# A change to a kernel

A Trainium2 kernel in raw Bass. Each change is traced through the code before it is run; then its result is given, and at the end why.

## The inputs

From the reference program:

~~~python
D_MODEL = 1024
BATCH = 1
SEQ = 512
DEPTH = 1
DEC_BATCH = 8
DEC_SEQ = 8
PAST_LEN = 1024
PAGE_SIZE = 128
N_META = 16
HEAD_DIM = 64
N_HEADS = D_MODEL // 128
N_KV = N_HEADS // 4
Q_PER_KV = N_HEADS // N_KV
WINDOW = 128
ATT_BLOCK = 128
GLA_HEADS = 4
GLA_DK = D_MODEL // 2
GLA_DV = D_MODEL
GLA_HK = GLA_DK // GLA_HEADS
GLA_HV = GLA_DV // GLA_HEADS
GLA_RANK = 16
GLA_TAU = 16.0
GLA_CHUNK = 64
N_GROUPS = 4
EXP_PER_GROUP = 8
N_EXPERTS = N_GROUPS * EXP_PER_GROUP
TOP_K = 2
D_EXPERT = D_MODEL // 4
DN_ALPHA = (2.0 * DEPTH) ** 0.25
DN_BETA = (8.0 * DEPTH) ** -0.25
EPS = 1e-5
IN_WIDTHS = (N_HEADS * HEAD_DIM, N_KV * HEAD_DIM, N_KV * HEAD_DIM, GLA_DK, GLA_DK, GLA_DV, GLA_RANK, GLA_DV, 2 * D_MODEL)
kernel_name = "hybrid_swa_gla_hmoe_decoder_step"
~~~

The reference program's inputs, by name, type and shape:

~~~text
x_prompt: float32 [1, 512, 1024]
x_sample: float32 [8, 8, 1024]
state_swa_k: float32 [1, 8, 128, 2, 64]
state_swa_v: float32 [1, 8, 128, 2, 64]
state_gla: float32 [1, 8, 4, 128, 256]
meta_tokens: float32 [16, 1024]
ln_emb_g: float32 [1024]
ln_emb_b: float32 [1024]
w_in: float32 [1, 1024, 5904]
b_gate: float32 [1, 2048]
attn_sink: float32 [1, 8]
w_alpha2: float32 [1, 16, 512]
b_alpha: float32 [1, 512]
gla_norm_g: float32 [1, 1024]
w_attn_br: float32 [1, 512, 1024]
w_gla_br: float32 [1, 1024, 1024]
w_out: float32 [1, 1024, 1024]
ln1_g: float32 [1, 1024]
ln1_b: float32 [1, 1024]
w_router_group: float32 [1, 1024, 4]
b_router_group: float32 [1, 4]
w_router_expert: float32 [1, 1024, 32]
b_router_expert: float32 [1, 32]
w_exp_gate: float32 [1, 32, 1024, 256]
w_exp_up: float32 [1, 32, 1024, 256]
w_exp_down: float32 [1, 32, 256, 1024]
ln2_g: float32 [1, 1024]
ln2_b: float32 [1, 1024]
~~~

## The kernel

This version passes the check below. Parts that the changes do not touch are left out, as marked.

~~~python
import concourse.bass as bass
from concourse import mybir
from contextlib import ExitStack
P = 128
D = 1024
KC = D // P
SEQ, NB_S, T_S, N_META = 512, 8, 8, 16
NS = NB_S * T_S
TQ = SEQ + NS
T = TQ + N_META
TILES = 5
# ... lines 12 to 17 stand in the diff
CH = 64
NCH = SEQ // CH
RANK = 16
N_EXP, N_GRP, EPG, F = 32, 4, 8, 256
EPS = 1e-5
ALPHA = 2.0 ** 0.25
C_Q, C_K, C_V, C_GQ, C_GK, C_GV, C_GA, C_GR, C_GATE = 0, 512, 640, 768, 1280, 1792, 2816, 2832, 3856
MAX_PAIRS = 33
# ... lines 26 to 32 stand in the diff
RING = 4
SLOT = KC * 256
PLACE = [0, 1, 2, 4, 3, 5]
OUT_PLACE = [0, 1, 2, 3]
CONST = {}
# ... lines 38 to 41 left out
    CONST[_n] = (_at, _w)
    _at += _w
CONST_W = _at
# ... lines 45 to 49 left out
VEC_W = _at
UNITS = [("p", j, pair) for j in range(4) for pair in range(4)] + [("s", bg, kv) for bg in range(2) for kv in range(2)]
BETWEEN = [(x, i) for x in (2, 3) for i in range(TILES)]
SU_ORDER = (0, 2, 1, 3)
def beside_states(g):
# ... lines 55 to 69 stand in the diff
    o += [(("v", i), "V") for i in range(TILES)]
    o += [(("gq", g, x), "V") for g in range(GH) for x in range(2)]
    o += [(("gk", g, x), "V") for g in range(GH) for x in range(2)]
    o += [(("gv", 0, i), "V") for i in range(TILES)]
    o += [(("ktok", 0), "V"), (("ktok", 1), "V")]
# ... lines 75 to 120 left out
def layout():
    at = {}
# ... lines 123 to 126 left out
        at[n] = top
        top += -(-w * 4 // 32) * 32
    at["end"] = top
    def inside(base, items):
        x = at[base]
        for n, w in items:
            at[n] = x
            x += -(-w * 4 // 32) * 32
        return x
# ... lines 136 to 152 left out
    at["wd0"], at["wd1"], at["wd2"] = mid + 2 * GU, mid + 2 * GU + DN, mid + 4 * GU - DN
    at["wgu2"] = mid + 2 * GU + 2 * DN
    at["wd2"] = at["wgu2"] + GU
    assert at["wd2"] + DN <= at["yaT"]
    at["wgu3"], at["wd3"], at["wd4"] = at["ring"], at["ring"] + GU, at["ring"] + GU + DN
# ... lines 158 to 171 stand in the diff
    ALU, ACT, AX = mybir.AluOpType, mybir.ActivationFunctionType, mybir.AxisListType
    ORDER = job_order()
    INDEX = {k: n for n, (k, _) in enumerate(ORDER)}
    DRAINER = dict(ORDER)
# ... lines 176 to 180 left out
    LAST_USE = weight_chunks()
    CHUNKS = [n for n, _ in LAST_USE]
    AT = layout()
    ctx = ExitStack()
    with ctx:
        arena_base = -(-nc.sbuf_base // 32) * 32
        ctx.enter_context(nc.sbuf_tensor("arena", [P, AT["end"] // 4], f32))
# ... lines 188 to 201 left out
        def sem(name):
            return ctx.enter_context(nc.semaphore(name))
        const = sb("const", [P, CONST_W])
# ... lines 205 to 209 left out
        ident, tri, ones = cst("ident"), cst("tri"), cst("ones")
        bias = cst("bias").rearrange("p (h k c) -> p h k c", h=4, k=2)
        sbias = cst("sbias").rearrange("p (k c) -> p k c", k=2)
# ... lines 213 to 215 left out
        ring = sb("ring", [P, RING + 2, SLOT])
        hx = sb("osb", [P, KC, T])
        ring_r = rounded("ring", [P, RING + 2, SLOT])
# ... lines 219 to 230 left out
        qT, kT, v, vm = sb("qT", [P, 4, SEQ]), sb("kT", [P, T]), sb("v", [P, TILES, P]), sb("vm", [P, P])
# ... lines 232 to 241 left out
        h1 = sb("h1", [P, TILES, D])
# ... lines 243 to 250 left out
        wgu = [[sb(f"wgu{2 * n + a}", [P, 2, KC, F]) for a in range(2)] for n in range(NSLOT)]
        wd = [[sb(f"wd{2 * n + a}", [P, 2, D]) for a in range(2)] for n in range(NSLOT)]
        Xg, XT, Yt = sb("Xg", [P, NX, D]), sb("XT", [P, KC, P]), sb("Yt", [P, NY, D])
        sil, act_, aT = sb("sil", [P, F]), sb("act", [P, F]), sb("aT", [P, 2, P])
        rowhot, onepair = sb("rowhot", [P, 10, P]), sb("onepair", [P, 10, 3, COLS])
        tbi = ctx.enter_context(nc.sbuf_tensor("tbi", [P, 4, COLS], i32))
        tbw = ctx.enter_context(nc.sbuf_tensor("tbw", [P, COLS], f32))
        w2 = ctx.enter_context(nc.sbuf_tensor("w2", [RANK, GH * HK], f32))
        Pv, Ut = [sb(f"Pv{n}", [P, D]) for n in range(NP)], sb("Ut", [P, D])
        z_stat = small[:, 204:212]
        lst = ctx.enter_context(nc.sbuf_tensor("lst", [1, 132], i32))
        idx = ctx.enter_context(nc.sbuf_tensor("idx", [P, 4, 2], i32))
# ... lines 263 to 279 left out
        def bank(key):
            return psum[INDEX[key] % NBANK]
        h_d = nc.dram_tensor("h_spill", [TILES * P, D], f32, kind="Internal").ap()
        h1_d = nc.dram_tensor("h1_rows", [TQ, D], f32, kind="Internal").ap()
        y_d = nc.dram_tensor("first_rows", [TQ, D], f32, kind="Internal").ap()
        w2_in = sem("w2_in")
# ... lines 286 to 291 stand in the diff
        ln_in = sem("ln_in")
        wchunk = [sem(f"wchunk{n}") for n in range(RING)]
        psum_full = sem("psum_full")
        act_drained = sem("act_drained")
# ... lines 296 to 303 left out
        h_split = sem("h_split")
        h_split2 = sem("h_split2")
# ... lines 306 to 339 left out
        h1_stored = sem("h1_stored")
# ... lines 341 to 343 left out
        h1_normal = sem("h1_normal")
        pool_held = sem("pool_held")
        hot_ready = sem("hot_ready")
        tb_ready = sem("tb_ready")
# ... lines 348 to 353 stand in the diff
        gathered = [sem(f"gathered{n}") for n in range(NX)]
        y_sent = [sem(f"y_sent{n}") for n in range(NY)]
        idx_ready = sem("idx_ready")
        x_scaled, dn_half = sem("x_scaled"), sem("dn_half")
# ... lines 358 to 364 left out
        prev_in = [sem(f"prev_in{n}") for n in range(NP)]
# ... lines 366 to 371 left out
        def wait_inputs(eng):
            for i in range(TILES):
                eng.wait_ge(x_in[i], 32 if i == TILES - 1 else 16)
        def wait_full(eng, key):
            eng.wait_ge(psum_full, INDEX[key] + 1)
        def chunk_parts(n):
            slot = ring[:, PLACE[CHUNKS.index(n) % RING], :]
            w_in = A["w_in"][0].rearrange("(k p) n -> p k n", p=P)
            place = slot.rearrange("p (k n) -> p k n", n=256)
# ... lines 381 to 387 stand in the diff
            cols = {"kv": C_K, "gq": C_GQ, "gk": C_GK, "gv": C_GV, "gatesA": C_GATE, "gatesB": C_GATE + D}
            name = n if n == "kv" else n[:-1]
            if name == "gr":
                return place, [(place[:, :, P * i:P * i + P], w_in[:, :, C_GR + P * (y + 4 * i):C_GR + P * (y + 4 * i) + P])
# ... lines 392 to 394 left out
            if name == "brB":
                return place, [(place, A["w_gla_br"][0].rearrange("(k p) n -> p k n", p=P)[:, :, x:x + 256])]
            wa = A["w_attn_br"][0].rearrange("(v t p) n -> v p t n", v=2, p=HD)
            return place[:, 0:4, :], [(place[HD * kv:HD * kv + HD, 0:4, :], wa[kv][:, :, x:x + 256]) for kv in range(2)]
        def chunk(n):
# ... lines 400 to 411 stand in the diff
        def use(g, n):
            return (g % n, g // n) if isinstance(g, int) else (FIXED % n, g + (FIXED // n - FIXED))
        def x_place(g):
            return (g % NX, g // NX) if isinstance(g, int) else (FIXED % NX, g + (FIXED // NX - FIXED))
# ... lines 416 to 419 left out
        def wait_previous(eng, g):
            n, k = prev_place(g)
            eng.wait_ge(prev_in[n], k * 16)
# ... lines 423 to 426 left out
        def wo_parts(x, kc):
            at, i, c = OUT_PLACE[2 * x + kc // 4], kc // 4, slice(kc % 4 * 512, kc % 4 * 512 + 512)
            return wo_hi[x][:, i, c], ring_r[:, at, c]
        def wait_chunk(eng, n):
            c = CHUNKS.index(n)
            total = sum(len(chunk_parts(m)[1]) for k, m in enumerate(CHUNKS[:c + 1]) if k % RING == c % RING)
            eng.wait_ge(wchunk[c % RING], 16 * total)
        @block.sync
        def _(sp):
            def wo_half_in(x):
                w = A["w_out"][0].rearrange("(k p) n -> p k n", p=P)[:, :, 512 * x:512 * x + 512]
                for i in range(2):
                    sp.dma_start(wo_places[x][i].rearrange("p (k n) -> p k n", n=512), w[:, 4 * i:4 * i + 4, :])\
                      .then_inc(wo_in[x], 16)
            sp.dma_start(const[:, 0:384], A["const"][:, 0:384]).then_inc(const_in, 16)
# ... lines 442 to 449 stand in the diff
                for place, src in chunk_parts(n)[1]:
                    sp.dma_start(place, src).then_inc(wchunk[c % RING], 16)
                if n == "q1":
                    sp.dma_start(const[:, 384:CONST_W], A["const"][:, 384:CONST_W]).then_inc(tables_in, 16)
            wait_full(sp, ("gB", 7, 1))
# ... lines 455 to 464 stand in the diff
            def expert(g, a):
                return slice(g + 16 * a, g + 16 * a + 1)
            wait_full(sp, ("bB", 7, 1))
            sp.wait_ge(h_back, 16 * TILES)
            gate_up_in(expert(0, 0), 0, 0)
            wait_full(sp, ("mix", 0, TILES - 1))
            gate_up_in(expert(0, 1), 0, 1)
            wait_full(sp, ("mix", 1, TILES - 1))
# ... lines 473 to 478 left out
            wait_full(sp, ("rt", TILES - 1))
            sp.wait_ge(gathered[0], 16)
            gate_up_in(expert(2, 0), 2, 0)
            down_in(expert(2, 0), 2, 0)
            gate_up_in(expert(2, 1), 2, 1)
            down_in(expert(2, 1), 2, 1)
# ... lines 485 to 492 stand in the diff
                for a in range(2):
                    down_in(experts[a], n, a)
            for g in range(NSLOT, FIXED):
                pair_gate_up_in(g, [expert(g, a) for a in range(2)])
# ... lines 497 to 499 left out
            sp.wait_ge(list_ready, 1)
# ... lines 501 to 506 left out
            sp.wait_ge(rows_out, pairs * 32)
            sp.sem_inc(all_stored, 1)
        @block.gpsimd
        def _(pool):
# ... lines 511 to 514 left out
            for i in range(TILES):
                cols = slice(i * P, i * P + ROWS_ALL[i])
                pool.wait_ge(h_hi2, i + 1)
                pool.tensor_tensor(hT_lo[:, 4:8, cols], hx[:, 4:8, cols], hT_hi[:, 4:8, cols], ALU.subtract)\
                    .then_inc(h_split2, 1)
            pool.dma_start(wrt[:, :, 0:4], A["w_router_group"][0].rearrange("(k p) n -> p k n", p=P)).then_inc(wrt_in, 16)
            pool.dma_start(wrt[:, :, 4:36], A["w_router_expert"][0].rearrange("(k p) n -> p k n", p=P)).then_inc(wrt_in, 16)
            for b in range(2):
                k, vv = (("state_swa_k", 5), ("state_swa_v", 6))[b]
                s_in = A[k][0]
                pool.dma_start(O[vv][0][:, 0:WINDOW - T_S], s_in[:, T_S:WINDOW]).then_inc(out_done, 16)
                OUTS[0] += 1
            pool.dma_start(y_d[0:SEQ, :], A["x_prompt"][0]).then_inc(y_set, 16)
            pool.dma_start(y_d[SEQ:TQ, :], A["x_sample"].rearrange("b t d -> (b t) d")).then_inc(y_set, 16)
            wait_job(pool, ("v", 4))
            pool.dma_start(vm[0:N_META, :], v[NS:NS + N_META, 4, :]).then_inc(rows_moved, 16)
            for b in range(8):
                pool.dma_start(vn[0:T_S, b, :], v[b * T_S:b * T_S + T_S, 4, :]).then_inc(rows_moved, 16)
# ... lines 533 to 562 left out
            for i in range(TILES):
                pool.dma_start(h1[0:ROWS[i], i, :], h_d[i * P:i * P + ROWS[i], :]).then_inc(h_back, 16)
            for i in range(TILES):
                pool.wait_ge(h1_ready, i + 1)
                pool.dma_start(h1_d[i * P:i * P + ROWS[i], :], h1[0:ROWS[i], i, :]).then_inc(h1_stored, 16)
            pool.dma_start(lng, A["ln2_g"][0].partition_broadcast(P)).then_inc(ln_in, 16)
            pool.dma_start(lnb, A["ln2_b"][0].partition_broadcast(P)).then_inc(ln_in, 16)
            pool.wait_ge(h1_stored, 16 * TILES)
            pool.wait_ge(y_set, 32)
            pool.wait_ge(tb_ready, 1)
            def hold(g):
                if not isinstance(g, int):
                    pool.sem_inc(pool_held, 1)
            def gather(g, rows):
                n, _ = x_place(g)
                pool.indirect_dma_start(out=Xg[:, n, :], out_offset=None, in_=h1_d[:, :],
                                        in_offset=bass.IndirectOffsetOnAxis(ap=rows, axis=0),
                                        bounds_check=TQ - 1, oob_is_err=False).then_inc(gathered[n], 16)
            def send(g, rows):
                n, _ = y_place(g)
                pool.wait_ge(y_rows, g + 1)
                hold(g)
                pool.indirect_dma_start(out=y_d[:, :], out_offset=bass.IndirectOffsetOnAxis(ap=rows, axis=0),
                                        in_=Yt[:, n, :], in_offset=None,
                                        bounds_check=TQ - 1, oob_is_err=False).then_inc(y_sent[n], 16)
            def previous(g, rows):
                n, k = y_place(g - 1) if isinstance(g, int) else (FIXED % NY, g + (FIXED // NY - FIXED - 1))
                pool.wait_ge(y_sent[n], k * 16 + 16)
                hold(g)
                n, k = prev_place(g)
                pool.indirect_dma_start(out=Pv[n], out_offset=None, in_=y_d[:, :],
                                        in_offset=bass.IndirectOffsetOnAxis(ap=rows, axis=0),
                                        bounds_check=TQ - 1, oob_is_err=False).then_inc(prev_in[n], 16)
            def finish(g, prompt, sample):
# ... lines 597 to 603 left out
                pool.indirect_dma_start(out=O[0][0], out_offset=bass.IndirectOffsetOnAxis(ap=prompt, axis=0), in_=rows,
                                        in_offset=None, bounds_check=SEQ - 1, oob_is_err=False).then_inc(rows_out, 16)
# ... lines 606 to 610 left out
            for g in range(FIXED):
                send(g, tbi[:, 1, g:g + 1])
                if g + NX <= FIXED:
                    gather(g + NX, tbi[:, 0, g + NX:g + NX + 1])
                if g == 0:
# ... lines 616 to 622 stand in the diff
                n, k = x_place(g)
# ... lines 624 to 640 stand in the diff
        @block.scalar
        def _(act):
            chain = [0]
            def link(ins):
# ... lines 645 to 647 left out
            for i in range(TILES):
                if i < 4:
                    act.dma_start(h[:, i, :], A["x_prompt"][0, i * P:i * P + P, :]).then_inc(x_in[i], 16)
                else:
                    act.dma_start(h[0:NS, i, :], A["x_sample"].rearrange("b t d -> (b t) d")).then_inc(x_in[i], 16)
                    act.dma_start(h[NS:NS + N_META, i, :], A["meta_tokens"]).then_inc(x_in[i], 16)
            def drain(key, out, in_, **kw):
                func = kw.pop("func", ACT.Copy)
                wait_full(act, key)
                act.activation(out, in_, func, **kw).then_inc(act_drained, 1)
            def std(n, i):
                act.wait_ge(ln_var, (i + 2) // 2 if n == 0 else 3 + i + 1)
                act.activation(rstd[:, 5 + i:6 + i], rstd[:, i:i + 1], ACT.Sqrt).then_inc(ln_std, 1)
            def sums(i):
                r = ROWS_ALL[i]
# ... lines 663 to 683 stand in the diff
                cols = slice(i * P, i * P + r)
                wait_full(act, ("hT", i, 0))
                for k in range(4):
                    ins = act.activation(hx[:, k, cols], bank(("hT", i, 0))[:, k * P:k * P + r], ACT.Identity,
                                         scale=vc("embg")[:, k:k + 1], bias=vc("embb")[:, k:k + 1])
# ... lines 689 to 719 stand in the diff
                act.activation(em[:, g, 0:8], dt_[:, b, 31:512:64], ACT.Exp, scale=1 / 16.0)
                link(act.activation(em[:, g, 8:9], dt_[:, b, TQ + 7:TQ + 8], ACT.Exp, scale=1 / 16.0))
                act.activation(den[:, b, :], dx[:, b, :], ACT.Exp, scale=-1 / 16.0)
                act.activation(dt_[:, b, :], dx[:, b, :], ACT.Exp, scale=1 / 16.0).then_inc(exp_ready, 1)
            def logs(pair):
                for g in pair:
# ... lines 726 to 728 left out
                    for x in range(2):
                        key = ("la", g, x)
                        wait_full(act, key)
                        act.activation(dx[:, b, x * HA:x * HA + HA], bank(key)[:, 0:HA], ACT.Identity,
                                       bias=vc("balpha")[:, g:g + 1]).then_inc(act_drained, 1)
# ... lines 734 to 736 left out
                link(ins)
                for g in pair:
                    ins = act.activation(dt_[:, g % 2, :], dt_[:, g % 2, :], ACT.Exp, scale=-1.0)
                link(ins)
# ... lines 741 to 753 stand in the diff
                drain(("k", x), kT[:, x * HA:x * HA + HA], bank(("k", x))[:, 0:HA])
            exps(2)
            exps(3)
            for n in ("gq1", "gk0", "gk1", "gv0", "gv2"):
                high(n)
            for x in range(2):
                drain(("kbT", x), kbT[:, 4 * x:4 * x + 4, :], bank(("kbT", x))[:, :].rearrange("p (k c) -> p k c", k=4))
            high("gv3")
            n = len(UNITS)
            for u in range(n + 2):
                if u < n:
# ... lines 765 to 767 left out
                    if kind == "p":
                        lo = 0 if a else WINDOW - N_META
# ... lines 770 to 778 left out
                if 0 <= w < n:
# ... lines 780 to 784 left out
                    if kind == "p" and a:
                        act.activation(pt, bk, ACT.Copy).then_inc(act_drained, 1)
                    elif kind == "p":
                        act.activation(pt[0:N_META, 0:3:2], bk[0:N_META, 0:3:2], ACT.Copy)
                        act.activation(pt[:, 1:4:2], bk[:, 1:4:2], ACT.Copy).then_inc(act_drained, 1)
                    else:
                        act.activation(pt[0:T_S, 1], bk[0:T_S, 1], ACT.Copy)
                        act.activation(pt[:, 0], bk[:, 0], ACT.Copy).then_inc(act_drained, 1)
# ... lines 793 to 805 left out
            def output_gate(t):
                for x in range(2):
                    drain(("gr", t, x), sg[:, t, x * HQ:x * HQ + HQ], bank(("gr", t, x))[:, 0:HQ], func=ACT.Silu)
            for g in range(GH):
                if g >= 2:
                    act.wait_ge(kes_ready, g - 1)
                drain(("keT", g, 0), kem[:, g % 2, 0:4, :], bank(("keT", g, 0))[:, :].rearrange("p (k c) -> p k c", k=4))
                r = ROWS_ALL[4]
                drain(("keT", g, 1), kem[0:r, g % 2, 4, :], bank(("keT", g, 1))[0:r, 0:P])
                if g == 0:
                    act.activation(lo_r, hT_lo[:, 0:5, :], ACT.Copy)
                    act.activation(lo_ln, hT_lo[:, 5:8, :], ACT.Copy).then_inc(lo_moved, 1)
# ... lines 818 to 823 left out
                for i in range(5):
                    key = ("go", g, i) if i < 4 else ("gso", g)
                    r = ROWS[i]
                    drain(key, osb[0:r, i, g * HV:g * HV + HV], bank(key)[0:r, 0:HV])
# ... lines 828 to 837 left out
            for i in range(TILES):
                cols = slice(i * P, i * P + ROWS[i])
                wait_job(act, ("yT", i, 1))
                act.activation(yg_hi[:, :, cols], sg[:, :, cols], ACT.Copy).then_inc(yg_high, 1)
            act.wait_ge(sp_out, 16 * GH)
            act.wait_ge(s0_out, 16 * GH)
            act.activation(ya_hi, yaT, ACT.Copy).then_inc(ya_high, 1)
            for y in range(4):
                if y:
                    high(f"gatesB{y}")
                for name, dst, o in (("gA", sgA, 0), ("gB", sgB, 8)):
                    for n in range(4):
# ... lines 850 to 852 left out
                        drain((name, m, x), dst[:, n, :], bank((name, m, x))[:, 0:HQ], func=ACT.Sigmoid,
                              bias=vc("bgate")[:, o + m:o + m + 1])
# ... lines 855 to 857 left out
            def out_high(x):
                act.wait_ge(wo_in[x], 32)
                for i in range(2):
                    act.activation(wo_hi[x][:, i, :], wo_places[x][i], ACT.Copy).then_inc(wo_high, 1)
            def mixed_high(i):
                cols = slice(i * P, i * P + ROWS[i])
                act.activation(mix_hi[:, :, cols], mixT[:, :, cols], ACT.Copy).then_inc(mix_high, 1)
# ... lines 865 to 875 left out
            for i in range(TILES + 1):
                if i:
                    r = ROWS[i - 1]
                    for x in range(2 if i < TILES else 0):
                        drain(("h1T", i - 1, x), h1T[:, 4 * x:4 * x + 4, (i - 1) * P:(i - 1) * P + r],
# ... lines 881 to 893 left out
            def drain_xt(g):
# ... lines 895 to 898 left out
                act.activation(xv, xv, ACT.Copy, scale=ALPHA / 2).then_inc(x_scaled, 1)
# ... lines 900 to 905 left out
            def drain_at(g):
                act.wait_ge(at_full, g + 1)
                act.activation(aT, psum[4][:, 0:F].rearrange("p (k c) -> p k c", k=2), ACT.Copy).then_inc(at_done, 1)
# ... lines 909 to 911 left out
            def squares(g):
                step(act.activation(epsc[:, 1:2], epsc[:, 0:1], ACT.Sqrt), g, 1)
                act.wait_ge(z_sum, g)
                for x in range(2):
                    step(act.activation(last_bank[:, :], Pv[prev_place(g)[0]][:, 512 * x:512 * x + 512], ACT.Square, bias=z_stat[:, 0:1],
                                        accum_out=z_stat[:, 1 + x:2 + x]), g, 2 + x)
                step(act.activation(z_stat[:, 4:5], z_stat[:, 1:2], ACT.Identity, scale=1.0 / D, bias=epsc[:, 0:1]), g, 4)
                act.activation(z_stat[:, 5:6], z_stat[:, 2:3], ACT.Sqrt, scale=1.0 / D, bias=z_stat[:, 4:5]).then_inc(z_sq, 1)
                step(act.activation(epsc[:, 1:2], epsc[:, 0:1], ACT.Silu), g, 5)
# ... lines 921 to 940 left out
        def _(dve):
# ... lines 942 to 951 left out
            def normalise(n, buf, i, r):
                dve.wait_ge(ln_std, (i + 2) // 2 if n == 0 else 3 + i + 1)
                link(dve.reciprocal(rstd[0:r, i:i + 1], rstd[0:r, 5 + i:6 + i]))
                return dve.tensor_scalar(buf[0:r, i, :], buf[0:r, i, :], mv[0:r, i, 0:1], rstd[0:r, i:i + 1],
                                         ALU.subtract, ALU.mult)
            def drain(key, out, in_):
                wait_full(dve, key)
                dve.tensor_copy(out, in_).then_inc(dve_drained, 1)
# ... lines 960 to 966 left out
            def measured(i):
                dve.wait_ge(x_in[i], 32 if i == TILES - 1 else 16)
                for x in range(2):
                    half_statistics(h, i, ROWS_ALL[i], x)
# ... lines 971 to 983 stand in the diff
                wait_full(dve, ("hT", i, 1))
                cols = slice(i * P, i * P + r)
                for k in range(4):
# ... lines 987 to 1008 stand in the diff
                dve.wait_ge(log_ready, g + 1)
                link(dve.scalar_tensor_tensor(dx[:, b, :], dx[:, b, :], 0.0, dt_[:, b, :], ALU.min, ALU.subtract))
                link(dve.tensor_tensor_scan(dt_[:, b, :], cst("scan"), dx[:, b, :], 0.0, ALU.mult, ALU.add))
                bp = dt_[:, b, 0:SEQ].rearrange("p (c t) -> p c t", t=CH)
# ... lines 1013 to 1038 left out
            for i in range(TILES):
                r = ROWS_ALL[i]
                drain(("v", i), v[0:r, i, :], bank(("v", i))[0:r, 0:P])
# ... lines 1042 to 1059 left out
            def gla_values(x, tiles):
                for i in tiles:
                    r = ROWS_ALL[i]
                    drain(("gv", x, i), gv[0:r, i, 256 * x:256 * x + 256], bank(("gv", x, i))[0:r, 0:256])
            gla_values(0, range(TILES))
            drain(("ktok", 0), ktok[:, 0, :], bank(("ktok", 0))[:, 0:P])
            drain(("ktok", 1), ktok[0:NS, 1, :], bank(("ktok", 1))[0:NS, 0:P])
            low("gv3")
            n = len(UNITS)
            for u in range(n + 3):
                if u < n:
# ... lines 1071 to 1074 left out
                    if kind == "p":
                        lo = 0 if a else WINDOW - N_META
                        sv = S[:, u % 3, :].rearrange("p (k c) -> p k c", k=2)[:, :, lo:256]
                        dve.tensor_tensor(sv, bank(key)[:, :].rearrange("p (k c) -> p k c", k=2)[:, :, lo:256],
                                          bias[:, b, :, lo:256], ALU.add).then_inc(dve_drained, 1)
# ... lines 1080 to 1091 left out
                if 0 <= w < n:
# ... lines 1093 to 1098 left out
                    if kind == "p":
                        lo = 0 if a else WINDOW - N_META
                        sv = S[:, w % 3, :].rearrange("p (k c) -> p k c", k=2)[:, :, lo:256]
                        dve.tensor_tensor(sv, sv, st[:, 12:14].rearrange("p (k c) -> p k c", c=1)
                                          .broadcast_to([P, 2, 256 - lo]), ALU.mult).then_inc(p_norm, 1)
# ... lines 1104 to 1113 left out
                if 0 <= w < n:
                    kind, a, b = UNITS[w]
                    kv = b // 2 if kind == "p" else b
                    rows = slice(HD * kv, HD * kv + HD)
                    src = bank(("o", w))
                    if kind == "p":
                        hl = 2 * (b % 2)
                        drain(("o", w), yaT[rows, hl:hl + 2, a * P:a * P + P],
                              src[rows, 0:2 * P].rearrange("p (x c) -> p x c", x=2))
                    else:
                        dst = yaT[rows, :, SEQ + 32 * a:SEQ + 32 * a + 32].rearrange("p h (b t) -> p b h t", t=T_S)
                        src = src[rows, 0:P].rearrange("p (b h t) -> p b h t", h=4, t=T_S)
# ... lines 1126 to 1133 left out
            for g in range(GH):
# ... lines 1135 to 1141 left out
                dve.tensor_copy(qz[:, :].rearrange("p (b r) -> p b r", r=72)[:, :, 0:T_S],
                                gq[:, g, SEQ:TQ].rearrange("p (b t) -> p b t", t=T_S)).then_inc(kes_ready, 1)
# ... lines 1144 to 1147 left out
                for x in range(2):
                    half = slice(64 * x, 64 * x + 64)
# ... lines 1150 to 1207 left out
            for i in range(TILES):
                cols = slice(i * P, i * P + ROWS[i])
# ... lines 1210 to 1241 left out
            def mixed_low(i):
                cols = slice(i * P, i * P + ROWS[i])
# ... lines 1244 to 1272 left out
            for i in range(TILES):
# ... lines 1274 to 1282 left out
                else:
                    normalise(1, h1, i, r).then_inc(h1_normal, 1)
# ... lines 1285 to 1292 left out
                dve.tensor_tensor(h1[0:r, i, :], h1[0:r, i, :], lnb[0:r, :], ALU.add).then_inc(h1_ready, 1)
# ... lines 1294 to 1320 left out
            dve.tensor_tensor(R["ex"], R["m2"], R["m1"], ALU.subtract).then_inc(rt_exp_in, 1)
# ... lines 1322 to 1338 left out
            dve.tensor_scalar(R["cnt"], bank(key)[:, 0:32], 1.0, 0.5, ALU.max, ALU.subtract).then_inc(dve_drained, 1)
# ... lines 1340 to 1348 left out
            link(dve.scalar_tensor_tensor(v3("V", 32), pos, 63.5, R["nt"].rearrange("p (i e) -> p i e", i=1)
                                          .broadcast_to([P, TILES, 32]), ALU.is_gt, ALU.mult))
            dve.tensor_tensor(v3("V", 32), v3("V", 32), pos, ALU.add).then_inc(dve_drained, 1)
# ... lines 1352 to 1374 left out
                dve.tensor_tensor(rowhot[:, 5 * n:5 * n + 5, :], cst("place").rearrange("p (c n) -> p c n", c=1)
                                  .broadcast_to([P, 5, P]), ten(R["p10"][:, 5 * n:5 * n + 5], P), ALU.is_equal)\
# ... lines 1377 to 1396 left out
            dve.tensor_copy(tbi[:, 2, :], second)
            link(dve.tensor_scalar(prompt, second, float(SEQ), float(2 * PAD_ROW), ALU.is_lt, ALU.mult))
            dve.scalar_tensor_tensor(tbi[:, 3, :], second, -float(SEQ), prompt, ALU.add, ALU.add).then_inc(finish_ready, 1)
            link(dve.tensor_scalar(lst[0:1, 128:129], R["inc"][0:1, 31:32], float(FIXED + 1), None, ALU.add))
# ... lines 1401 to 1409 stand in the diff
            def drain_xt(g):
                dve.wait_ge(xt_full, g + 1)
                dve.tensor_copy(XT[:, 4:8, :], psum[1][:, :].rearrange("p (k c) -> p k c", k=4)).then_inc(xt_dve, 1)
            def gate(g):
# ... lines 1414 to 1427 left out
            def added(g):
# ... lines 1429 to 1434 left out
                dve.tensor_scalar(z_stat[:, 0:1], z_stat[:, 3:4], -1.0 / D, None, ALU.mult).then_inc(z_sum, 1)
            def normal(g):
                dve.wait_ge(rows_out, g * 32)
                dve.wait_ge(z_sum, g)
                dve.scalar_tensor_tensor(Ut, Pv[prev_place(g)[0]], z_stat[:, 0:1], lng, ALU.add, ALU.mult).then_inc(u_done, 1)
                dve.wait_ge(z_sq, g)
                dve.reciprocal(z_stat[:, 6:7], z_stat[:, 5:6]).then_inc(z_rstd, 1)
                dve.wait_ge(z_rstd, g)
                dve.wait_ge(u_done, g)
                dve.scalar_tensor_tensor(Ut, Ut, z_stat[:, 6:7], lnb, ALU.mult, ALU.add).then_inc(z_ready, 1)
            drain_xt(0)
# ... lines 1446 to 1451 stand in the diff
                if g + 2 <= FIXED:
                    drain_xt(g + 2)
                if g > 1:
                    added(g - 1)
# ... lines 1456 to 1461 left out
            with dve.Fori(FIXED, pairs) as g:
# ... lines 1463 to 1465 left out
                dve.wait_ge(w_ready, g + (1 - FIXED))
# ... lines 1467 to 1471 left out
        def _(pe):
# ... lines 1473 to 1485 left out
            def feature_job(key, w, cols, lo, n):
                bk = open_bank(key)
                m = cols.stop - cols.start
                for kc in range(KC):
                    ins = split_product(bk[0:m, 0:n], (w[0][:, kc, cols], w[1][:, kc, cols]),
                                        (hT_hi[:, kc, lo:lo + n], phase["lo"](kc)[:, lo:lo + n]), kc == 0, kc == KC - 1)
                full(ins)
# ... lines 1493 to 1501 left out
            def turn(i):
                r = ROWS_ALL[i]
                pe.wait_ge(xn_ready, i + 1)
                for x in range(2):
                    bk = open_bank(("hT", i, x))
                    for k in range(4):
                        c = (4 * x + k) * P
# ... lines 1509 to 1544 stand in the diff
            w = parts("kv")
            for x in range(2):
                feature_job(("k", x), w, slice(0, P), x * HA, HA)
            for i in range(TILES):
# ... lines 1549 to 1591 left out
            def turn(u):
                kind, a, b = UNITS[u]
                pe.wait_ge(p_norm, u + 1)
                bk = open_bank(("pT", u))
                if kind == "p":
                    for kv in range(2):
                        c = kv * 256
                        if a:
                            pe.transpose(bk[:, c:c + P], S[:, u % 3, c:c + P], ident[:, :])
                        else:
                            pe.transpose(bk[0:N_META, c:c + P], S[:, u % 3, c + P - N_META:c + P], ident[:, :])
                        ins = pe.transpose(bk[:, c + P:c + 256], S[:, u % 3, c + P:c + 256], ident[:, :])
                else:
                    pe.transpose(bk[:, 0:P], S[:, u % 3, 0:P], ident[:, :])
                    ins = pe.transpose(bk[0:T_S, P:2 * P], S[:, u % 3, P:P + T_S], ident[:, :])
                full(ins)
            def values(u):
# ... lines 1609 to 1611 left out
                kv = b // 2 if kind == "p" else b
                rows = bk[HD * kv:HD * kv + HD, :]
                cols = slice(HD * kv, HD * kv + HD)
# ... lines 1615 to 1649 left out
            for g in range(GH):
# ... lines 1651 to 1665 left out
                for c in range(-1, NCH):
# ... lines 1667 to 1676 left out
                    if n >= 0:
                        _, t, x = beside_states(g)[n]
# ... lines 1679 to 1748 left out
            def mix_job(x, i):
                bk = open_bank(("mix", x, i))
                r = ROWS[i]
                cols = slice(i * P, i * P + r)
# ... lines 1753 to 1818 left out
            def gate_up(g):
                n, k = use(g, NSLOT)
                bk = psum[2 + use(g, 2)[0]]
                pe.wait_ge(xt_act, g + 1)
# ... lines 1823 to 1828 stand in the diff
                                        start=(kc == 0), stop=(kc == KC - 1))
                ins.then_inc(gu_full[n], 1)
            def turn_a(g):
                pe.wait_ge(act_done, g + 1)
# ... lines 1833 to 1867 left out
def constants():
# ... lines 1869 to 1893 left out
    for kv in range(2):
# ... lines 1895 to 1908 left out
    at = np.arange(64)
    row = 32 * (at // 32) + 4 * (at % 8) + at // 8 % 4
    place = np.zeros(P)
    place[row], place[64 + row] = at, 64 + at
    put("place", np.tile(place, (P, 1)))
# ... lines 1914 to 1950 left out
    A = {n: nc.dram_tensor(f"in_{n}", a.shape, _mybir.dt.from_np(a.dtype), kind="ExternalInput").ap()
         for n, a in arrays.items()}
# ... lines 1953 to 1957 left out
~~~

## The check

Each version is built for the chip and then run in the instruction-level simulator with its race detector on. The run must end, and the outputs must be finite and agree with the reference within bounds. A version can fail by a data race, a semaphore race, a deadlock, NaN or inf, wrong values, a read of memory that it has not written, or a refusal by the build. The simulator fills memory that was never written with NaN and refuses most reads of bytes that still belong to an earlier tile. The race detector takes semaphore waits and drains, with what follows from them, as order. Queue order serves between TensorE's matmuls and transposes, except in the row-tile case below; on another engine it does not order a compute instruction's write after an earlier compute instruction's read, whatever the distance. It also counts as data races, when nothing orders them, two engines on one PSUM bank and 32-partition quadrant, reads included; two matmuls from different row tiles of one tiling mode into one bank and quadrant; and two Pool instructions in which different Q7 cores both read or both write the same 16 partitions, the cores being counted from each operand's start partition. A wait on an engine's compute instruction covers its earlier compute instructions. Most reads of SBUF or PSUM bytes last written under another tensor's name are refused, padding included.

## Change 1, to the kernel above

~~~diff
--- before.py
+++ after.py
@@ -12,6 +12,8 @@
 ROWS = [P, P, P, P, NS]
 ROWS_ALL = [P, P, P, P, NS + N_META]
 HQ = TQ // 2
+Q0 = 256
+Q_COLS = [(0, Q0), (Q0, TQ - Q0)]
 HA = T // 2
 HEADS, N_KV, HD, WINDOW = 8, 2, 64, 128
 GH, HK, HV = 4, 128, 256
@@ -26,7 +28,7 @@
 FIXED = 15
 NSLOT = 3
 COLS = MAX_PAIRS + 1
-NX, NY, NP = 3, 1, 2
+NX, NY, NP = 4, 1, 2
 ROUND = 12582912.0
 PAD_ROW = 4096
 NBANK = 8
@@ -55,15 +57,16 @@
     return [("gr", t, x) for t in (g - 1, g + 3) for x in range(2)] if g else [("gv", 1, i) for i in range(TILES)]
 def job_order():
     o = []
-    for i in range(TILES):
-        o += [(("hT", i, 0), "A"), (("hT", i, 1), "V")]
-        if i == 2:
-            o.append((("q", 0, 0), "A"))
-    o += [(("q", t, x), "A") for t, x in ((1, 0), (0, 1), (1, 1))]
+    def turned(i):
+        return [(("hT", i, 0), "A"), (("hT", i, 1), "V")]
+    def queries(jobs):
+        return [(("q", t, x), "A") for t, x in jobs]
+    o += turned(0) + turned(1) + queries([(0, 0)]) + turned(2) + queries([(1, 0)]) + turned(3) + turned(4)
+    o += queries([(2, 0), (3, 0)])
     o += [(("ga", x), "V") for x in range(2)]
     for g in (0, 1):
         o += [(("la", g, x), "A") for x in range(2)]
-    o += [(("q", t, x), "A") for t in (2, 3) for x in range(2)]
+    o += queries([(t, 1) for t in range(4)])
     for g in (2, 3):
         o += [(("la", g, x), "A") for x in range(2)]
     o += [(("k", x), "A") for x in range(2)]
@@ -158,14 +161,16 @@
     assert at["wd4"] + DN <= mid
     at["wgu4"], at["onepair"] = at["osb"], at["osb"] + GU
     assert at["onepair"] + 4 * 10 * 3 * COLS <= at["R"]
-    inside("h1", [("Xg", NX * D), ("Yt", NY * D), ("Pv1", D)])
+    inside("h1", [("Xg", NX * D), ("Yt", NY * D)])
     at["wgu5"], at["wd5"] = at["h1T"], at["h1T"] + GU
     assert at["wd5"] + DN <= top
     inside("yaT", [("sil", F), ("act", F), ("aT", F), ("Ut", D)])
-    at["XT"] = at["rowhot"] = at["const"] + 4 * CONST["bias"][0]
-    assert at["XT"] % 32 == 0 and at["rowhot"] + 4 * 10 * P <= at["const"] + 4 * CONST["cmask"][0]
+    at["rowhot"] = at["const"] + 4 * CONST["bias"][0]
+    at["Pv1"] = at["const"] + 4 * CONST["tri"][0]
+    at["XT"] = at["Pv1"] + 4 * D
     at["Pv0"] = at["XT"] + 4 * KC * P
-    assert at["Pv0"] + 4 * D <= at["const"] + 4 * CONST["sbias"][0]
+    assert at["XT"] >= at["rowhot"] and at["XT"] % 32 == 0 and at["rowhot"] + 4 * 10 * P <= at["const"] + 4 * CONST["cmask"][0]
+    assert at["Pv0"] + 4 * D <= at["const"] + 4 * CONST["bmask"][0]
     return at
 def decoder_kernel(nc, A, O):
     f32, i32 = mybir.dt.float32, mybir.dt.int32
@@ -286,6 +291,7 @@
         h_scaled = sem("h_scaled")
         xn_ready = sem("xn_ready")
         wrt_in = sem("wrt_in")
+        q_in, q_high, q_split = sem("q_in"), sem("q_high"), sem("q_split")
         x_in = [sem(f"x_in{i}") for i in range(TILES)]
         const_in = sem("const_in")
         tables_in = sem("tables_in")
@@ -348,6 +354,7 @@
         ids_ready = sem("ids_ready")
         list_ready = sem("list_ready")
         wg_in = [sem(f"wg_in{n}") for n in range(NSLOT)]
+        wg_in2 = [sem(f"wg_in2{n}") for n in range(NSLOT)]
         wd_in = [sem(f"wd_in{n}") for n in range(NSLOT)]
         gu_full = [sem(f"gu_full{n}") for n in range(NSLOT)]
         dn_full = [sem(f"dn_full{n}") for n in range(NSLOT)]
@@ -381,7 +388,8 @@
             y = int(n[-1]) if n[-1].isdigit() else 0
             x = 256 * y
             if n[0] == "q":
-                return place, [(place, A["w_q"].rearrange("(k p) n -> p k n", p=P)[:, :, x:x + 256])]
+                src = A["w_q"].rearrange("(k p) n -> p k n", p=P)[:, :, x:x + 256]
+                return place, [(place, src)] if x else [(place[:, :, P:], src[:, :, P:])]
             if n == "ga":
                 place = slot[:, 0:KC * RANK].rearrange("p (k n) -> p k n", n=RANK)
                 return place, [(place, w_in[:, :, C_GA:C_GA + RANK])]
@@ -400,12 +408,19 @@
             return chunk_parts(n)[0]
         def flat(n):
             w = KC * RANK if n == "ga" else 4 * 256 if n[:3] == "brA" else SLOT
-            c, high = PLACE[CHUNKS.index(n) % RING], PLACE[RING + CHUNKS.index(n) % 2]
+            c, high = PLACE[CHUNKS.index(n) % RING], PLACE[RING + (1 if n == "q0" else CHUNKS.index(n) % 2)]
+            if n == "ga":
+                return ring[:, c, 0:w], ring_r[:, c, 0:w], ring_r[:, c, w:2 * w]
             return ring[:, c, 0:w], ring_r[:, c, 0:w], ring_r[:, high, 0:w]
         def parts(n):
             w = RANK if n == "ga" else 256
             _, low, high = flat(n)
             return [ap.rearrange("p (k n) -> p k n", n=w) for ap in (high, low)]
+        def first_queries():
+            lo, hi = (ring_r[:, PLACE[0], :], ring_r[:, PLACE[RING + 1], :])
+            return [ap.rearrange("p (k n) -> p k n", n=256)[:, :, 0:P] for ap in (chunk("q0").rearrange("p k n -> p (k n)"), lo, hi)]
+        def second_queries():
+            return [ap.rearrange("p (k n) -> p k n", n=256)[:, :, P:] for ap in flat("q0")]
         def wait_split(eng, n):
             eng.wait_ge(w_split, CHUNKS.index(n) + 1)
         wo_places = [[ring[:, OUT_PLACE[2 * x + i], :] for i in range(2)] for x in range(2)]
@@ -442,8 +457,11 @@
             sp.dma_start(vec, A["vec"]).then_inc(const_in, 16)
             for c, n in enumerate(CHUNKS):
                 if c == 0:
+                    sp.wait_ge(x_in[0], 16)
+                    sp.dma_start(chunk("q0")[:, :, 0:P], A["w_q"].rearrange("(k p) n -> p k n", p=P)[:, :, 0:P])\
+                      .then_inc(q_in, 16)
                     sp.wait_ge(x_in[2], 16)
-                if c == 2:
+                if c == 1:
                     wait_inputs(sp)
                 if c >= RING:
                     wait_full(sp, LAST_USE[c - RING][1])
@@ -455,10 +473,14 @@
             wo_half_in(0)
             wait_full(sp, ("bA", 7, 1))
             wo_half_in(1)
+            def gate_up_part(e, n, a, part):
+                kcs = slice(4 * part, 4 * part + 4)
+                for half, w in enumerate(("w_exp_gate", "w_exp_up")):
+                    src = A[w][0][e, :, :].rearrange("e (p k) f -> p (e k) f", p=P)[:, kcs, :]
+                    sp.dma_start(wgu[n][a][:, half, kcs], src).then_inc((wg_in if part == 0 else wg_in2)[n], 16)
             def gate_up_in(e, n, a):
-                for half, w in enumerate(("w_exp_gate", "w_exp_up")):
-                    sp.dma_start(wgu[n][a][:, half], A[w][0][e, :, :].rearrange("e (p k) f -> p (e k) f", p=P))\
-                      .then_inc(wg_in[n], 16)
+                for part in range(2):
+                    gate_up_part(e, n, a, part)
             def down_in(e, n, a):
                 sp.dma_start(wd[n][a][:, :, :], A["w_exp_down"][0][e, :, :].rearrange("e (p k) n -> p (e k) n", p=P))\
                   .then_inc(wd_in[n], 16)
@@ -485,8 +507,9 @@
             def pair_gate_up_in(g, experts):
                 n, k = use(g, NSLOT)
                 sp.wait_ge(gu_full[n], k)
-                for a in range(2):
-                    gate_up_in(experts[a], n, a)
+                for part in range(2):
+                    for a in range(2):
+                        gate_up_part(experts[a], n, a, part)
             def pair_down_in(g, experts):
                 n, k = use(g, NSLOT)
                 sp.wait_ge(dn_full[n], k)
@@ -616,7 +639,8 @@
                     pool.wait_ge(finish_ready, 1)
                 if g:
                     finish(g - 1, tbi[:, 2, g - 1:g], tbi[:, 3, g - 1:g])
-                previous(g + 1, tbi[:, 2, g + 1:g + 2])
+                if g + 1 < FIXED:
+                    previous(g + 1, tbi[:, 2, g + 1:g + 2])
             finish(FIXED - 1, tbi[:, 2, FIXED - 1:FIXED], tbi[:, 3, FIXED - 1:FIXED])
             pairs = pool.value_load(lst[0:1, 128:129], min_val=FIXED + 1, max_val=MAX_PAIRS)
             with pool.Fori(FIXED, pairs) as g:
@@ -624,17 +648,17 @@
                 pool.wait_ge(gathered[n], k * 16 + 16)
                 wait_y_free(pool, g)
                 hold(g)
-                wait_previous(pool, g)
-                hold(g)
                 pool.wait_ge(rows_out, g * 32)
                 hold(g)
                 pool.tensor_copy(idx[:, :, :], tbi[:, :, bass.ds(g, 2)]).then_inc(idx_ready, 1)
                 pool.wait_ge(idx_ready, g + (1 - FIXED))
                 hold(g)
+                previous(g, idx[:, 2, 0:1])
                 send(g, idx[:, 1, 0:1])
                 gather(g + 1, idx[:, 0, 1:2])
                 finish(g, idx[:, 2, 0:1], idx[:, 3, 0:1])
-                previous(g + 1, idx[:, 2, 1:2])
+                wait_previous(pool, g)
+                hold(g)
             pool.wait_ge(out_done, 16 * OUTS[0])
             pool.wait_ge(sp_out, 16 * GH)
             pool.wait_ge(s0_out, 16 * GH)
@@ -663,21 +687,26 @@
                 act.wait_ge(x_in[i], 32 if i == TILES - 1 else 16)
                 link(act.activation(gq_flat[0:r, 0:D], h[0:r, i, :], ACT.Copy, accum_out=mv[0:r, i, 1:2]))
                 link(act.activation(mv[0:r, i, 0:1], mv[0:r, i, 1:2], ACT.Copy, scale=-1.0 / D))
+            def squares(i):
+                r = ROWS_ALL[i]
                 link(act.activation(gq_flat[0:r, 0:D], h[0:r, i, :], ACT.Square, bias=mv[0:r, i, 0:1],
                                     accum_out=mv[0:r, i, 1:2]))
                 act.wait_ge(eps_set, 1)
                 act.activation(rstd[0:r, 5 + i:6 + i], mv[0:r, i, 1:2], ACT.Sqrt, scale=1.0 / D, bias=epsc[0:r, 0:1])\
                    .then_inc(ln_sum, 1)
+            sums(1)
             std(0, 0)
-            sums(1)
-            std(0, 2)
+            squares(1)
+            act.wait_ge(q_in, 16)
+            src, _, dst = first_queries()
+            act.activation(dst, src, ACT.Copy).then_inc(q_high, 1)
             act.wait_ge(const_in, 16 * 2)
             def high(n):
                 k = CHUNKS.index(n)
                 wait_chunk(act, n)
-                if k >= 2:
-                    wait_full(act, dict(LAST_USE)[CHUNKS[k - 2]])
-                src, _, dst = flat(n)
+                if k >= 3:
+                    wait_full(act, dict(LAST_USE)["q0" if n == "kv" else CHUNKS[k - 2]])
+                src, _, dst = flat(n) if k else second_queries()
                 act.activation(dst, src, ACT.Copy).then_inc(w_hi, 1)
             def turned(i):
                 r = ROWS_ALL[i]
@@ -689,31 +718,40 @@
                 ins.then_inc(act_drained, 1)
                 wait_job(act, ("hT", i, 0))
                 act.activation(hT_hi[:, 0:4, cols], hx[:, 0:4, cols], ACT.Copy).then_inc(h_hi, 1)
+            def turned_rest(i):
+                cols = slice(i * P, i * P + ROWS_ALL[i])
                 wait_job(act, ("hT", i, 1))
                 act.activation(hT_hi[:, 4:8, cols], hx[:, 4:8, cols], ACT.Copy).then_inc(h_hi2, 1)
             def drain_q(t, x):
                 key = ("q", t, x)
                 if x == 0:
-                    drain(key, qT[:, t, 0:HQ], bank(key)[:, 0:HQ], scale=HD ** -0.5)
+                    drain(key, qT[:, t, 0:Q0], bank(key)[:, 0:Q0], scale=HD ** -0.5)
                 else:
                     wait_full(act, key)
-                    act.activation(qT[:, t, HQ:SEQ], bank(key)[:, 0:SEQ - HQ], ACT.Copy, scale=HD ** -0.5)
+                    act.activation(qT[:, t, Q0:SEQ], bank(key)[:, 0:SEQ - Q0], ACT.Copy, scale=HD ** -0.5)
                     act.activation(qs[:, :, t * T_S:t * T_S + T_S],
-                                   bank(key)[:, SEQ - HQ:HQ].rearrange("p (b t) -> p b t", t=T_S), ACT.Copy,
+                                   bank(key)[:, SEQ - Q0:TQ - Q0].rearrange("p (b t) -> p b t", t=T_S), ACT.Copy,
                                    scale=HD ** -0.5).then_inc(act_drained, 1)
             turned(0)
+            turned(1)
+            turned_rest(0)
+            turned_rest(1)
+            sums(3)
+            std(0, 2)
+            squares(3)
             high("q0")
-            turned(1)
-            sums(3)
+            std(0, 4)
+            drain_q(0, 0)
             turned(2)
-            std(0, 4)
+            turned_rest(2)
             high("ga")
-            drain_q(0, 0)
-            turned(3)
-            turned(4)
-            for t, x in ((1, 0), (0, 1), (1, 1)):
-                drain_q(t, x)
             high("q1")
+            drain_q(1, 0)
+            for i in (3, 4):
+                turned(i)
+                turned_rest(i)
+            drain_q(2, 0)
+            drain_q(3, 0)
             def exps(g):
                 b = g % 2
                 act.wait_ge(dec_ready, g + 1)
@@ -741,13 +779,13 @@
                 for g in pair:
                     act.activation(dt_[:, g % 2, :], dt_[:, g % 2, :], ACT.Ln, bias=1.0).then_inc(log_ready, 1)
             logs((0, 1))
+            drain_q(0, 1)
+            drain_q(1, 1)
             high("kv")
-            for x in range(2):
-                drain_q(2, x)
+            drain_q(2, 1)
+            drain_q(3, 1)
             exps(0)
             exps(1)
-            for x in range(2):
-                drain_q(3, x)
             logs((2, 3))
             high("gq0")
             for x in range(2):
@@ -971,13 +1009,11 @@
                 statistics(i, ROWS_ALL[i])
             measured(0)
             normalise(0, h, 0, ROWS_ALL[0]).then_inc(xn_ready, 1)
-            measured(2)
             centred(1).then_inc(xn_ready, 1)
-            normalise(0, h, 2, ROWS_ALL[2]).then_inc(xn_ready, 1)
             dve.wait_ge(const_in, 16 * 2)
             def low(n):
                 dve.wait_ge(w_hi, CHUNKS.index(n) + 1)
-                src, dst, high = flat(n)
+                src, dst, high = flat(n) if n != "q0" else second_queries()
                 dve.tensor_tensor(dst, src, high, ALU.subtract).then_inc(w_split, 1)
             def turned(i):
                 r = ROWS_ALL[i]
@@ -987,22 +1023,33 @@
                     ins = dve.tensor_scalar(hx[:, 4 + k, cols], bank(("hT", i, 1))[:, k * P:k * P + r],
                                             vc("embg")[:, 4 + k:5 + k], vc("embb")[:, 4 + k:5 + k], ALU.mult, ALU.add)
                 ins.then_inc(dve_drained, 1)
+            def turned_rest(i):
+                cols = slice(i * P, i * P + ROWS_ALL[i])
                 dve.wait_ge(h_hi, i + 1)
                 dve.tensor_tensor(hT_lo[:, 0:4, cols], hx[:, 0:4, cols], hT_hi[:, 0:4, cols], ALU.subtract)\
                    .then_inc(h_split, 1)
             turned(0)
+            dve.wait_ge(q_high, 1)
+            src, dst, high = first_queries()
+            dve.tensor_tensor(dst, src, high, ALU.subtract).then_inc(q_split, 1)
             turned(1)
-            turned(2)
-            low("q0")
+            turned_rest(0)
+            turned_rest(1)
+            measured(2)
+            normalise(0, h, 2, ROWS_ALL[2]).then_inc(xn_ready, 1)
             measured(4)
             centred(3).then_inc(xn_ready, 1)
+            low("q0")
             normalise(0, h, 4, ROWS_ALL[4]).then_inc(xn_ready, 1)
-            turned(3)
-            turned(4)
+            turned(2)
+            turned_rest(2)
             low("ga")
+            low("q1")
+            for i in (3, 4):
+                turned(i)
+                turned_rest(i)
             for x in range(2):
                 drain(("ga", x), gaT[0:RANK, x * HA:x * HA + HA], bank(("ga", x))[0:RANK, 0:HA])
-            low("q1")
             dve.wait_ge(tables_in, 16)
             def decay(g):
                 b = g % 2
@@ -1401,9 +1448,6 @@
             key = ("tbw",)
             wait_full(dve, key)
             dve.tensor_copy(tbw[:, :], last_bank[:, 0:COLS])
-            dve.wait_ge(h1_stored, 16 * TILES)
-            for n in range(NP):
-                dve.memset(Pv[n], 0.0)
             dve.tensor_copy(lst[0:1, 0:128], last_bank[0:1, P:2 * P]).then_inc(dve_drained, 1)
             wait_job(dve, key)
             dve.sem_inc(list_ready, 1)
@@ -1446,6 +1490,8 @@
             gate(0)
             drain_xt(1)
             dve.wait_ge(ln_in, 96)
+            for n in range(NP):
+                dve.memset(Pv[n], 0.0)
             for g in range(FIXED):
                 if g + 1 < FIXED:
                     gate(g + 1)
@@ -1509,36 +1555,37 @@
                         ins = pe.transpose(bk[:, k * P:k * P + r], h[0:r, i, c:c + P], ident[0:r, 0:r])
                     full(ins)
             def query_job(t, x):
-                feature_job(("q", t, x), parts(f"q{t // 2}"), slice(t % 2 * P, t % 2 * P + P), x * HQ, HQ)
+                feature_job(("q", t, x), parts(f"q{t // 2}"), slice(t % 2 * P, t % 2 * P + P), *Q_COLS[x])
             def decay_job(g):
                 for x in range(2):
                     bk = open_bank(("la", g, x))
                     full(pe.matmul(bk[:, 0:HA], w2[0:RANK, g * P:g * P + P], gaT[0:RANK, x * HA:x * HA + HA], start=True,
                                    stop=True))
-            for i in range(3):
-                turn(i)
+            def wait_turned(n):
+                pe.wait_ge(h_split, n)
+                pe.wait_ge(h_split2, n)
+            turn(0)
+            turn(1)
+            pe.wait_ge(q_split, 1)
+            wait_turned(2)
+            query_job(0, 0)
+            turn(2)
             wait_split(pe, "q0")
-            pe.wait_ge(h_split, 3)
-            pe.wait_ge(h_split2, 3)
-            query_job(0, 0)
+            query_job(1, 0)
             turn(3)
             turn(4)
-            query_job(1, 0)
-            pe.wait_ge(h_split, 5)
-            pe.wait_ge(h_split2, 5)
-            query_job(0, 1)
-            query_job(1, 1)
-            wait_split(pe, "ga")
+            wait_split(pe, "q1")
+            query_job(2, 0)
+            query_job(3, 0)
+            wait_turned(5)
             for x in range(2):
                 feature_job(("ga", x), parts("ga"), slice(0, RANK), x * HA, HA)
             wait_job(pe, ("ga", 1))
             pe.wait_ge(w2_in, 16)
             decay_job(0)
             decay_job(1)
-            wait_split(pe, "q1")
-            for t in (2, 3):
-                for x in range(2):
-                    query_job(t, x)
+            for t in range(4):
+                query_job(t, 1)
             decay_job(2)
             decay_job(3)
             wait_split(pe, "kv")
@@ -1823,6 +1870,8 @@
                 pe.wait_ge(xt_dve, g + 1)
                 pe.wait_ge(wg_in[n], k * 64 + 64)
                 for kc in range(KC):
+                    if kc == KC // 2:
+                        pe.wait_ge(wg_in2[n], k * 64 + 64)
                     for a in range(2):
                         t = slice(64 * a, 64 * a + 64)
                         ins = pe.matmul(bk[t, :].rearrange("p (h f) -> p h f", h=2), XT[:, kc, t], wgu[n][a][:, :, kc, :],
~~~

### Trace

1. Hunks in order.
- Constants: `Q_COLS` = [(0,256),(256,320)] and `NX` 4.
- `job_order`: a new bank order for the hT and q jobs.
- `layout`: `Pv1` leaves h1 for const at tri; `XT` and `Pv0` follow it.
- Semaphores: `q_in`, `q_high`, `q_split`, `wg_in2[3]`.
- `chunk_parts` and `flat`: q0 is cut in two column halves, and the high places of q0 and ga move.
- SP: an early DMA of half of q0, and gate/up weights in two kc parts.
- Pool: `previous(FIXED)` moves into the dynamic loop.
- ACT, DVE: LayerNorm, turns, high/low and q drains are reordered; the Pv memsets move.
- PE: new job order, `wait_split(pe, "ga")` gone, an extra wait in `gate_up`.

2. Bank order. `ORDER` gives 0 hT00, 1 hT01, 2 hT10, 3 hT11, 4 q00, 5 hT20, 6 hT21, 7 q10, 8-11 the turns of tiles 3 and 4, 12 q20, 13 q30, 14-15 ga, 16-19 la, 20-23 q(t,1), 24-27 la. PE issues turn 0, turn 1, q00, turn 2, q10, turns 3 and 4, q20, q30, ga, la 0 and 1, q(0..3,1), la 2 and 3, which is the same list. ACT drains hT00, hT10, q00, hT20, q10, hT30, hT40, q20, q30, la, q01, q11, q21, q31, la, again in order. DVE drains hT01 to hT41 and then ga. The counts behind `psum_full`, `act_drained` and `dve_drained` agree.

3. Can the front end deadlock? DVE `measured(0)` raises `ln_var` to 1, and ACT `std(0, 0)` answers it. `squares(1)` feeds `centred(1)`. PE turns 0 and 1 on `xn_ready` 1 and 2. ACT turns 0 and 1 and raises `h_hi` to 2; DVE splits; Pool follows `h_hi2`. ACT then runs `sums(3)` and stands at `std(0, 2)` for `ln_var` 2, which DVE's `measured(2)` gives without needing anything later from ACT. `measured(4)` gives 3 before `centred(3)`, which takes its sum from `squares(3)`, already ahead of `std(0, 4)`. `low("q0")` needs `w_hi` 1, and `high("q0")` comes before `std(0, 4)`. DVE `normalise` of tile 4 needs `ln_std` 3. No cycle appears, and `xn_ready` still rises in the tile order 0, 1, 2, 3, 4.

4. Is q0 complete for each reader? The first DMA fills columns 0:128 with `q_in`; ACT waits 16, writes the high half and raises `q_high`; DVE writes the low half and raises `q_split`; PE waits `pe.wait_ge(q_split, 1)` before q(0,0), whose columns are 0:128. The one remaining part of q0 fills 128:256, and `wait_chunk` counts one part, 16. `second_queries` covers those columns and PE waits `wait_split(pe, "q0")` before q(1,0). The conditional in `return place, [...] if x else [...]` binds to the list only, so the tuple is intact.

5. High places. q0 goes to `PLACE[5]` = 5; ga uses words 128:256 of its own slot; q1, index 2, goes to `PLACE[4]` = 3; kv, index 3, to place 5; gq0 to place 3. kv must wait for q0's last use, and `"q0" if n == "kv"` asks for it. gq0 waits for `CHUNKS[2]`, which is q1. ACT drains q(1,1) before `high("kv")` and q(3,1) before `high("gq0")`, so neither wait can block itself. The table `weight_chunks` is left out; q(1,1) and q(3,1) remain the last uses in the PE order.

6. The removed ga wait: `w_split` rises q0, ga, q1 on DVE, and PE has passed `wait_split(pe, "q1")`, value 3, before the ga jobs. That covers it. Token ranges: q(t,0) reads 0:256, tiles 0 and 1, behind `wait_turned(2)`. q(t,1) reads 256:576 behind `wait_turned(5)`. Its 320 fp32 columns fit one bank's 512. The drain puts 256 into `qT` and 64 into `qs`, `SEQ - Q0` to `TQ - Q0`.

7. ACT's `logs((2, 3))` now follows `exps(1)` without the q3 drains between. Those drains waited only on PE, so they gave no order for `dx` either; the protecting lines in `logs` are left out, and the printed change removes none of them.

8. h1 space: Xg 4·D plus Yt D is 5·D, exactly `TILES`·D. Gathers into Xg follow `pool.wait_ge(h1_stored, 16 * TILES)`. DVE lost its own `h1_stored` wait; its `Pv1` has left h1, and Yt writes follow gathered rows through PE, so that order is inherited.
For `NX` 4, item 15 has slot 3 and k = 15 + (3 - 15) = 3, so 64 is awaited; items 3, 7, 11, 15 give four gathers. The static loop issues the last at g = 11. The initial gathers are left out.

9. Const reuse: is anything there still live? `Pv1` starts at tri, `XT` lies 1024 words on, at or after rowhot's start, and `Pv0` ends by bmask. PE reads of tri, ones and rowhot precede its transposes of item 0, so `xt_full` covers them before `XT` is written. tri and the bias tables serve routing and attention. ident is needed in the expert loop; the printed lookup order is ident, tri, ones and the first load is 384 words, but the offsets are left out. Nothing shows ident above tri.

10. Pv memset, now after `dve.wait_ge(ln_in, 96)`. Pool's first `previous(1)` comes after `send(0)`, which waits `y_rows` 1. The Yt lines are left out, but DVE's work on item 0's rows falls inside the loop after the memsets, so the zero fill comes first and, at the first gather into each slot, rows skipped by the bounds check hold zeros.

11. The dynamic loop, g = 15: Pool waits `rows_out` 480, so finish(14) and all reads of item 13's Pv slot are over. `previous(15)` waits `y_sent` at (15-1)·16+16 = 240, fifteen sends. `send(15)` then goes out while previous(15) may still read `y_d`. Is that a race? The Trainium skill says DMAs are not ordered by sharing a queue. The static loop has the same pair: send(g+1) after previous(g+1) with no printed wait for `previous(g+1)` between. The rows decide: previous reads rows whose first expert was sent by an earlier item, while send writes the rows whose first expert is in this item. Both choices of a token fall in one group, while experts g and g+16 lie in different groups, so fixed items keep them disjoint. For the overflow items the table lines are left out; a row in both would already have lacked its first half before the change.
At g = 16, `wait_previous` at the end of the last trip protects `idx[:, 2]` from the next copy, and `rows_out` 512 protects the Pv slot. Holds per trip stay equal in number.

12. Gate/up parts: per item `wg_in` gets 2 experts × 2 halves × 16 = 64 and `wg_in2` the same. PE waits `k * 64 + 64` on the first at kc 0 and on the second at kc 4, where part 1 begins. SP refills after `gu_full[n]`, so no later increment meets an earlier wait. Six more semaphores are taken; the total is not printed.

13. Weighing: no printed line closes into a failure. The riskiest new access is previous(g) in flight beside send(g) on `y_d`, closed by row disjointness and the `y_sent` wait. Second is const reuse, closed by `xt_full` and the late memset. The forecast is a pass, with doubt left for the unseen offsets.

Verdict before the run: it passes the check (chance of passing: 77 in 100).

### Result

The version passed the check. It also gave the right result on a Trainium2 chip.

## Why change 1 passed

A near version produced NaN or inf:

~~~text
NonfiniteError: dt.float32@Pv0_79_127_set:[[1024, 128], [1, 512]]_acted has 50688 nonfinite elements, 77.34375%
~~~

From that version to this one:

~~~diff
--- before.py
+++ after.py
@@ -1491,4 +1491,6 @@
             drain_xt(1)
             dve.wait_ge(ln_in, 96)
+            for n in range(NP):
+                dve.memset(Pv[n], 0.0)
             for g in range(FIXED):
                 if g + 1 < FIXED:
~~~

The easiest place to break is the zero fill of `Pv`. Each item gathers with `bounds_check=TQ - 1, oob_is_err=False`, so a padded row index writes nothing and that partition keeps its old content. The change deletes the fill beside `dve.tensor_copy(tbw[:, :], last_bank[:, 0:COLS])` and moves `Pv1` into `const`, so a fill is needed at a point where the const tables are dead: `dve.memset(Pv[n], 0.0)` after `dve.wait_ge(ln_in, 96)`, ahead of the expert loop.

The near version has no fill in either place. Its message gives 50688 nonfinite elements for a 128 by 512 pattern with row step 1024, which is 99 whole rows of 512 columns. That is consistent with 29 rows landed and 99 skipped. The `Pv0` name and the 512-wide shape fit the ScalarE `ACT.Square` read in `squares`; that this is the instruction is only likely, since the message names no instruction.

The deciding rule is the stated failure by NaN or inf, together with the code's skipped rows, which keep their old content. The const load had already written the bytes under `Pv0`, so the skipped rows likely held that old content and not the NaN of never written memory. The kernel before the change was protected by the old memset pair. Whether stale rows would reach an output on a chip was not run.

The trace in hindsight. The forecast was right. Step 10 decided it: it put the memsets before the first `previous(1)` and said skipped rows "hold zeros", which is what the near version lacks. The recounts hold: bank indices up to 27, 64 for slot 3, 240 for `y_sent`, 480 and 512 for `rows_out`, six new semaphores. Step 5 took the chunk order from the left-out `weight_chunks`. Step 9 left const offsets open, step 10 the left-out `y_rows` increments, and step 11 guessed that both choices of a token share a group. The pass settles those for the checker on this input; the chip run gave the right result.

To carry over. When a buffer filled by a bounds-checked gather that skips rows is moved and its zero fill relocated, check that a fill still precedes the first gather and comes after the last read of the bytes it now overlays.
